# A change to a kernel

A Trainium2 kernel in Tile. Each change is traced through the code before it is run; then its result is given, and at the end why.

## The inputs

From the reference program:

~~~python
D_MODEL = 1024
BATCH = 1
SEQ = 512
DEPTH = 1
D_CONV = 1024
CONV_K = 31
D_RNN = 1280
LRU_HEADS = 16
LRU_BLOCK = D_RNN // LRU_HEADS
LRU_CONV_K = 4
LRU_C = 8.0
D_FF = ((int(math.ceil(8 * D_MODEL / 3)) + 255) // 256) * 256
IN_SPLITS = (2 * D_CONV, D_RNN, D_RNN, D_MODEL, D_MODEL)
D_IN = sum(IN_SPLITS)
EPS = 1e-6
kernel_name = "hybrid_conformer_conv_rglru_gated_block"
_drawn_inputs = setup_inputs
def setup_inputs(seed: int = 0) -> dict:
    key = jax.random.key(seed)
    ks = jax.random.split(key, 32)
    f32 = jnp.float32
    L = DEPTH
    def nrm(k, shape, fan_in, scale=1.0):
        return jax.random.normal(k, shape, f32) * (scale * fan_in ** -0.5)
    def small(k, shape, s=0.02):
        return jax.random.normal(k, shape, f32) * s
    x = jax.random.normal(ks[0], (BATCH, SEQ, D_MODEL), f32)
    a0 = jax.random.uniform(ks[16], (L, D_RNN), f32, 0.9, 0.999)
    lru_lambda = jnp.log(a0) - jnp.log1p(-a0)
    return {
        "x": x,
        "norm1_g": 1.0 + small(ks[1], (L, D_MODEL)),
        "w_in": nrm(ks[2], (L, D_MODEL, D_IN), D_MODEL),
        "b_in": small(ks[3], (L, D_IN)),
        "conv_dw_w": nrm(ks[4], (L, CONV_K, D_CONV), CONV_K),
        "conv_dw_b": small(ks[5], (L, D_CONV)),
        "conv_ln_g": 1.0 + small(ks[6], (L, D_CONV)),
        "conv_ln_b": small(ks[7], (L, D_CONV)),
        "conv_w_out": nrm(ks[8], (L, D_CONV, D_MODEL), D_CONV),
        "conv_b_out": small(ks[9], (L, D_MODEL)),
        "lru_conv_w": nrm(ks[10], (L, LRU_CONV_K, D_RNN), LRU_CONV_K),
        "lru_conv_b": small(ks[11], (L, D_RNN)),
        "lru_wa": nrm(ks[12], (L, LRU_HEADS, LRU_BLOCK, LRU_BLOCK), LRU_BLOCK),
        "lru_ba": small(ks[13], (L, D_RNN)),
        "lru_wx": nrm(ks[14], (L, LRU_HEADS, LRU_BLOCK, LRU_BLOCK), LRU_BLOCK),
        "lru_bx": small(ks[15], (L, D_RNN)),
        "lru_lambda": lru_lambda,
        "lru_w_out": nrm(ks[17], (L, D_RNN, D_MODEL), D_RNN),
        "w_mix_out": nrm(ks[18], (L, D_MODEL, D_MODEL), D_MODEL),
        "norm2_g": 1.0 + small(ks[19], (L, D_MODEL)),
        "ffn_w1": nrm(ks[20], (L, D_MODEL, D_FF), D_MODEL),
        "ffn_w3": nrm(ks[21], (L, D_MODEL, D_FF), D_MODEL),
        "ffn_w2": nrm(ks[22], (L, D_FF, D_MODEL), D_FF),
        "norm_f_g": 1.0 + small(ks[23], (D_MODEL,)),
    }
def setup_inputs(seed=0):
    import zlib
    import numpy as np
    out = dict(_drawn_inputs(seed))
    spreads = {}
    factors = {'norm1_g': 5.179,
     'b_in': 2.971,
     'conv_dw_b': 16.362,
     'conv_ln_g': 40.078,
     'conv_ln_b': 42.212,
     'conv_b_out': 30.379,
     'lru_conv_b': 11.073,
     'lru_ba': 41.321,
     'lru_bx': 35.742,
     'norm2_g': 16.303,
     'norm_f_g': 24.489}
    for name, (base, spread) in spreads.items():
        noise = np.random.default_rng([zlib.crc32(name.encode()), seed]).standard_normal(out[name].shape)
        drawn = base * np.exp(spread * noise) if base else spread * noise
        out[name] = __import__('jax').numpy.asarray(drawn.astype(out[name].dtype))
    for name, factor in factors.items():
        out[name] = (out[name] * factor).astype(out[name].dtype)
    return out
~~~

## The kernel

This version passes the check below. Parts that the changes do not touch are left out, as marked.

~~~python
from contextlib import ExitStack, nullcontext
import concourse.bass as bass
import concourse.tile as tile
from concourse import mybir
from concourse.masks import make_identity
from concourse._compat import with_exitstack
F32 = mybir.dt.float32
F32R = mybir.dt.float32r
AF = mybir.ActivationFunctionType
ALU = mybir.AluOpType
P = 128
T = 512
D = 1024
DC = 1024
DR = 1280
DF = 2816
KC = 31
KL = 4
EPS = 1e-6
LRU_C = 8.0
NH, HB = 16, 80
NT = T // P
ND = D // P
NR = DR // P
NF = DF // P
SLOTS, SHORT = 63, 5
RAW = 4
HL = 5
AHEAD = 4
BEHIND = 5
WARM = 13
PACK = HB // 2
ROWS_G = HB + PACK
MEAN_LAG, LAG = 9, 7
LANE_IN, LANE_OUT, XB_LAG, STEP_ROOM, LOAD_AHEAD, GATE_LAG = 3, 0, 1, 8.3, 2, 2
PIECES = 3
OUT_PIECES = {0: "1", 1: "111", 2: "01", 3: "11", 4: "111", 5: "101", 6: "111", 7: "111", 8: "101", 9: "101", 10: "100"}
SEVEN = (1, 2, 3, 4, 5, 6, 7, 8, 9, 10)
BEGUN, BEGUN_LATER = (1, 2), (3,)
SUMS_AT, SUMS_STEP, SUMS_LAG, STORE_LAG = 3, 3, 2, 2
STORED_LAG = 3
SUMS_DENSE, SUMS_OWN, SUMS_EACH = 22, 40, (56, 68)
F_LATE, F_AT, OUT_MIX, MIX_LATE_LAG, LATE_LAG = 2, 6, 1, 2, 8
OUT_IN = 0
KEPT = {2: 1, 3: 2, 4: 3, 5: 4, 6: 5, 7: 6, 8: 7, 9: 7, 10: 7}
ROWS = [
# ... lines 47 to 51 left out
def head_rows(h):
    c0, c1, out = HB * h, HB * h + HB, []
    while c0 < c1:
        n = min(c1, P * (c0 // P + 1)) - c0
        out.append((c0 // P, c0 % P, c0 - HB * h, n))
        c0 += n
    return out
@with_exitstack
def tile_block(ctx, tc, a, out):
    nc = tc.nc
    pool = lambda name, bufs, **k: ctx.enter_context(tc.tile_pool(name=name, bufs=bufs, **k))
# ... lines 63 to 68 left out
    def tiles(tag, bufs):
        p_ = pool(tag, bufs)
        return lambda name, dtype=F32: p_.tile([P, T], dtype, tag=tag, name=name)
    longt, shortt = tiles("long", SLOTS), tiles("short", SHORT)
    def pairt(name, dtype=F32R):
        return longt(f"{name}h", dtype), longt(f"{name}l", dtype)
    def bank(name):
        return psum.tile([P, T], F32, tag="mm", name=name)
    def bank2(name):
        return psum2.tile([P, T], F32, tag="cv", name=name)
    vec, act, pe, pool_e = nc.vector, nc.scalar, nc.tensor, nc.gpsimd
    newest = {}
    put_off = []
    def sub(eng, o, x, y):
        return eng.tensor_tensor(out=o, in0=x, in1=y, op=ALU.subtract)
    def split_to(h, l, full, eng, copy=act.copy):
        copy(h, full)
        if eng is None:
            put_off.append((l, full, h.bitcast(F32)))
            return h, l
        last = sub(eng, l, full, h.bitcast(F32))
        newest["sub" if eng is pool_e else "low"] = last.ins
        return h, l
    def first_parts(h, l, full):
        for cs in (slice(0, T), slice(T, 2 * T)):
            (pool_e if cs.start else vec).tensor_copy(h[:, cs], full[:, cs])
            newest["sub"] = sub(pool_e, l[:, cs], full[:, cs], h[:, cs].bitcast(F32)).ins
        return h, l
    def copy_halves(h, full):
        act.copy(h[:, :T], full[:, :T])
        act.copy(h[:, T:], full[:, T:])
    def lows_put_off(behind):
        while put_off:
            with tc.issue_after(behind):
                sub(vec, *put_off.pop(0))
    def split(name, full, eng, p_=None, copy=act.copy):
        p_ = p_ or pairt(name)
        return split_to(*p_, full, eng, copy)
    chunks = []
    held = {}
    emitted = [0]
    loaded_raw = {}
    def wchunk(key, src, kt, cols, where="hl", lo=pool_e, after=None):
        chunks.append((key, src, kt, cols, where, lo, after))
    def load_chunk(i):
        key, src, kt, cols = chunks[i][:4]
        raw = raws.tile([P, 1024], F32, tag="raw", name=f"raw_{key}")
        if i == 0:
            for k in range(0, kt, 4):
                nc.sync.dma_start(raw[:, k * cols : (k + 4) * cols].rearrange("p (k n) -> p k n", k=4), src[:, k : k + 4, :])
        elif callable(src):
            src(raw)
        else:
            newest["load"] = newest["any"] = nc.sync.dma_start(raw[:, : kt * cols].rearrange("p (k n) -> p k n", k=kt), src).ins
        loaded_raw[i] = raw
    def emit_chunk():
        key, src, kt, cols, where, lo, after = chunks[emitted[0]]
# ... lines 126 to 131 left out
        if where == "gate":
            hl = hls.tile([P, 2, 1024], F32R, tag="hl", name=f"hl_{key}")
# ... lines 134 to 136 left out
        elif where == "hl":
            hl = hls.tile([P, 2, 1024], F32R, tag="hl", name=f"hl_{key}")
            if emitted[0] == 1:
                h, l = first_parts(hl[:, 0, :n], hl[:, 1, :n], rv)
            else:
                h, l = split_to(hl[:, 0, :n], hl[:, 1, :n], rv, lo, act.copy if emitted[0] > 2 else copy_halves)
            held[key] = (h.rearrange("p (k n) -> p k n", k=kt), l.rearrange("p (k n) -> p k n", k=kt))
        else:
            held[key] = [
                split_to(longt(f"{key}h{i}", F32R), longt(f"{key}l{i}", F32R), rv[:, i * T : (i + 1) * T], lo)
                for i in range(2)
            ]
    def emit_to(n):
        while emitted[0] < min(len(chunks), n):
            emit_chunk()
    def weights(key, ahead=AHEAD):
        i = next(i for i, c in enumerate(chunks) if c[0] == key)
        emit_to(i + 1 + ahead)
        newest["at"] = i
        return held.pop(key)
    w_in = a["w_in"][0].rearrange("(k p) n -> p k n", p=P)
    def w_in_chunk(m):
        wchunk(f"in{m}", w_in[:, :, m * P : (m + 1) * P], ND, P, lo=vec if len(chunks) == 1 else pool_e)
    GLU, RX, RG, GA, GB = 0, 16, 26, 36, 44
    gate_view = lambda v: v.rearrange("p (g e m n) -> p g e m n", g=2, e=2, m=2)
    def gate_chunk(q):
        def load(raw):
            v = gate_view(raw[:, :640])
            for g, name in enumerate(("lru_wa", "lru_wx")):
                w = a[name][0, 2 * q : 2 * q + 2]
                nc.sync.dma_start(v[PACK:ROWS_G, g, :, 0, :], w.rearrange("h r c -> r h c"))
                nc.sync.dma_start(v[:PACK, g].rearrange("p e m n -> p (e m) n"), w.rearrange("h (m r) c -> r (h m) c", m=2))
        def below(rv, h):
            x, y_ = (gate_view(v)[:ROWS_G] for v in (rv, h))
            act.copy(y_[:, :, :, 0, :], x[:, :, :, 0, :])
            sub(pool_e, y_[:, :, :, 1, :], x[:, :, :, 0, :], y_[:, :, :, 0, :].bitcast(F32))
            newest["sub"] = pool_e.tensor_copy(y_[:PACK, :, :, 1, :], x[:PACK, :, :, 1, :]).ins
        wchunk(f"gate{q}", load, 1, 640, where="gate", after=below)
    ORDER = """u0 u1 rx0 rx1 gb0 rx2 u2 gb1 h0 rx3 h1 h2 u3 rx4 h3 u4 h4 gb2 h5 rx5 h6 rg0 rx6 h7 u5 rx7 h8 gb3 rg1 rg2 rx8 h9 h10 rg3 gb4 u6 h11 rx9 h12 u7 h13 gb5 rg4 rg5 rg6 ga0 gb6 h14 ga1 gb7 ga2 rg7 h15 ga3 rg8 ga4 ga5 rg9 ga6 ga7""".split()
    ORDER = [(t.rstrip("0123456789"), int(t.lstrip("abcdefghijklmnopqrstuvwxyz"))) for t in ORDER]
# ... lines 177 to 186 left out
    for j in range(8):
        for hf in range(2):
            wchunk(f"lo{j}_{hf}", lru_out[:, 5 * hf : 5 * hf + 5, j * P : (j + 1) * P], 5, P, lo=vec)
    conv_out = a["conv_w_out"][0].rearrange("(k p) n -> p k n", p=P)
    for j in [0, 4, 1, 5, 2, 6, 3, 7]:
        wchunk(f"co{j}", conv_out[:, :, j * P : (j + 1) * P], ND, P, lo=vec)
    dram = ctx.enter_context(tc.tile_pool(name="dram", bufs=1, space=bass.MemoryType.DRAM))
    IN_PLACE = ("t2", "t1", "t4", "t3")
    class Quartered:
        def __init__(self, name, w, kh, lo, parts=(), step=None, on_pool=(), put_off=()):
            self.name, self.w, self.kh = name, w, kh
            self.step = step or 1
            self.tile = lambda k, i: k + kh * i if self.step == 1 else 2 * k + i
            self.parts = {n: [None] * kh for n in parts}
            self.all_sums = [dram.tile([P, 4, T], F32, tag=f"{name}t_{k}", name=f"{name}t_{k}") for k in range(kh)]
            self.sums = {(n, k): self.all_sums[k][:, i, :] for i, n in enumerate(IN_PLACE) if n not in parts for k in range(kh)}
            self.at = {}
            def quarter(n, k):
                if n[0] == "t":
                    return self.sums[n, k]
                i, h = int(n[1]) - 1, int(n[2]) - 1
                return w[:, self.tile(k, i), h * T : (h + 1) * T]
            def chunk(key, of):
                def load(raw_t):
                    for i, q in enumerate(of):
                        nc.sync.dma_start(raw_t[:, i * T : (i + 1) * T], quarter(*q))
                for i, q in enumerate(of):
                    self.at[q] = (f"{name}{key}", i)
                wchunk(f"{name}{key}", load, len(of), T, lo=None if key in put_off else pool_e if key in on_pool else lo)
# ... lines 216 to 222 left out
        def order(self):
            return [self.tile(k, i) for k in range(self.kh) for i in range(2)]
        def get(self, k, *names, ahead=AHEAD):
            out = []
            for n in names:
                if n in self.parts:
                    out.append(self.parts[n][k])
                    continue
                key, i = self.at[n, k]
                if key not in self.loaded:
                    self.loaded[key] = weights(key, ahead)
                h, l = self.loaded[key]
                out.append((h[:, i, :], l[:, i, :]))
            return out
        loaded = {}
        def make_sums(self, k):
            q = [raws.tile([P, 1024], F32, tag="raw", name=f"{self.name}ws{k}_{i}") for i in range(2)]
            for i, v in enumerate(q):
                nc.sync.dma_start(v, self.w[:, self.tile(k, i), :])
# ... lines 242 to 258 left out
    KF = NF // 2
    f_sums = {k: dram.tile([P, 2, 2, 1024], F32, tag=f"fs{k}", name=f"fs{k}") for k in SEVEN}
    def f_quarter(n, k, w_, c0, c1):
        c, j = 4 * (int(n[1]) - 1), 2 * k + int(n[2]) - 1
        return w_[:, c + c0 : c + c1, j * P : (j + 1) * P]
    WHERE = {
# ... lines 265 to 267 left out
    def f_both(n, k, lo=vec):
        def load(raw_t):
            for i, w_ in enumerate((w1, w3)):
                if n[0] == "b":
                    src = f_quarter(n, k, w_, 0, 4)
                else:
                    c, e, _ = WHERE[n]
                    src = f_sums[k][:, i, int(c[1]), :].rearrange("p (k n) -> p k n", k=4)[:, :, e * P : (e + 1) * P]
                newest["any"] = nc.sync.dma_start(raw_t[:, i * T : (i + 1) * T].rearrange("p (k n) -> p k n", k=4), src).ins
        wchunk(f"f{n}_{k}", load, 8, P, lo=lo)
    def f_chunks(k, some=("b2", "t0", "t1")):
        for n in some:
            for i, w_ in enumerate((w1, w3)):
                if n == "b2":
                    src = w_[:, 4:8, 2 * k * P : 2 * (k + 1) * P]
                else:
                    src = f_sums[k][:, i, int(n[1]), :].rearrange("p (k n) -> p k n", k=4)
                wchunk(f"f{n}{i}_{k}", src, 4, 2 * P, lo=vec)
    def f_piece(k, i, c):
        quarters = (w1, w3)[i].rearrange("p (h n) c -> p n h c", n=2)[:, c, :, 2 * k * P : 2 * (k + 1) * P]
        return f"{k}_{i}_{c}", [quarters], f_sums[k][:, i].rearrange("p m (k c n) -> p c m k n", k=2, c=2)[:, c]
    def o_piece(k, c):
        four = outq.w.rearrange("p (k h) (e n) -> p h k e n", h=2, e=2)
        cs = slice(256 * c, 256 * c + 256)
        return f"o{k}_{c}", [four[:, h, k, :, cs] for h in range(2)], outq.all_sums[k][:, :, cs]
    def piece_load(name, halves, queue=nc.sync):
        raw = wsums.tile([P, 1024], F32, tag="wsum", name=f"fws{name}")
        n = 1024 // len(halves)
        for h, src in enumerate(halves):
            queue.dma_start(raw[:, h * n : h * n + n].rearrange("p (e n) -> p e n", n=256), src)
        return raw
    def piece_sums(raw, dest, eng):
        if len(dest.shape) == 4:
            of = raw.rearrange("p (h k e n) -> p h e k n", h=2, k=2, e=2)
        else:
            of = raw.rearrange("p (h e n) -> p h e n", h=2, e=2)
        q11, q12, q21, q22 = (of[:, h, e] for h in range(2) for e in range(2))
        sub(eng, q22, q22, q12)
        sub(eng, q12, q12, q11)
        eng.tensor_tensor(out=q11, in0=q22, in1=q11, op=ALU.add)
        sub(eng, q21, q21, q11)
    def piece_store(raw, dest, queue=nc.sync):
        if len(dest.shape) == 4:
            dest = dest.rearrange("p m k n -> p (m k) n")
        return queue.dma_start(dest, raw.rearrange("p (m n) -> p m n", n=256))
# ... lines 313 to 327 left out
                def sums(raw=raw, dest=dest, own=n >= SUMS_OWN):
                    with tc.issue_after(newest["sub"]):
                        piece_sums(raw, dest, pool_e)
                        if own:
                            piece_store(raw, dest, pool_e)
                            return
                    def stores():
                        with tc.issue_after(newest["load"]):
                            piece_store(raw, dest)
                    stores_due.append((emitted[0] + STORE_LAG, stores))
# ... lines 338 to 365 left out
    x2_kept = [[dram.tile([P, T], F32, tag=f"x2k{t}{h}", name=f"x2k{t}{h}") for h in range(2)] for t in range(NT)]
    n_rows = sum(n for _, n in ROWS)
    n_first = ROWS[0][1]
    par = consts.tile([P, n_rows], F32, name="par")
# ... lines 370 to 381 left out
    rowt = [longt(f"rows{b}") for b in range(row_at(n_rows - 1)[0] + 1)]
    heads_b = longt("rowsh")
    pool_e.memset(heads_b[: 2 * NH, :P], 0.0)
    def load_head_rows():
        for g, name in enumerate(("lru_ba", "lru_bx")):
            nc.sync.dma_start(heads_b[g * NH : (g + 1) * NH, :HB], a[name][0].rearrange("(h p) -> h p", p=HB))
    def load_rows(i, queue=nc.sync):
        lo, m, src = parts[i]
        b, r = row_at(lo)
        queue.dma_start(rowt[b][r : r + m, :P], src)
    x_nat = a["x"].rearrange("b (t p) d -> p (b t) d", p=P)
    wide = [wsums.tile([P, 1024], F32, tag="wsum", name=f"x{t}") for t in range(PIECES)]
    xt = [[w[:, :T], w[:, T:]] for w in wide] + [[longt(f"x{t}{h}") for h in range(2)] for t in range(PIECES, NT)]
    def load_x(t):
        if t < PIECES:
            nc.sync.dma_start(wide[t], x_nat[:, t, :])
            return
        for h in range(2):
            nc.sync.dma_start(xt[t][h], x_nat[:, t, h * T : (h + 1) * T])
    eps_t = consts.tile([P, 1], F32, name="eps_t")
    vec.memset(eps_t, EPS)
    warm = consts.tile([P, 1], F32, name="warm")
    act.activation(warm, eps_t, AF.Sqrt)
    first = [i for i, (lo, _, _) in enumerate(parts) if lo < n_first]
    for i in first:
        load_rows(i, nc.scalar)
    bh = consts.tile([HB, 2 * NH], F32, name="bh")
    ident = consts.tile([P, P], F32, name="ident")
    make_identity(nc, ident)
    ones = consts.tile([P, P], F32, name="ones")
    vec.memset(ones, 1.0)
    onesr = consts.tile([P, P], F32R, name="onesr")
    act.copy(onesr, ones)
    wp = bank2("warm")
    for _ in range(WARM):
        pe.matmul(wp[:, :P], ones, ones, start=True, stop=True)
    load_x(0)
    load_x(1)
    def rows_turned(c0, c1):
        pt = bank2(f"par_ps{c0}")
        for c in range(c0, c1, P):
            m = min(P, c1 - c)
            pe.transpose(pt[:, c - c0 : c - c0 + m], rowt[row_at(c)[0]][:m, :P], ident[:m, :m])
        at = T - 2 * NH
        if c0:
            pe.transpose(pt[:, at:], heads_b[: 2 * NH, :P], ident[: 2 * NH, : 2 * NH])
        (vec.tensor_copy if c0 else act.copy)(par[:, c0:c1], pt[:, : c1 - c0])
        if c0:
            act.activation(bh, pt[:HB, at:], AF.Copy, scale=0.5)
    def pc(name, i):
        return par[:, col[name] + i : col[name] + i + 1]
    def mm3(ps, ws, xs, lo_last=False):
        n = 3 * len(ws)
        i = 0
        three = [((wh, xh), (wh, xl), (wl, xh)) for (wh, wl), (xh, xl) in zip(ws, xs)]
        if lo_last:
            three = [q[:2] for q in three] + [q[2:] for q in three]
        for l, r in (q for qs in three for q in qs):
            pe.matmul(ps, l, r, start=i == 0, stop=i == n - 1)
            i += 1
    def w_tiles(key, kt, ahead=AHEAD):
        h, l = weights(key, ahead)
        return [(h[:, k, :], l[:, k, :]) for k in range(kt)]
    stats = consts.tile([P, 3 * NT, 3], F32, name="stats")
    n_stats = [0]
    def rstd_mean(ss):
        vec.tensor_scalar(out=ss[:, 0:1], in0=ss[:, 0:1], scalar1=1.0 / D, scalar2=EPS, op0=ALU.mult, op1=ALU.add)
    def rstd_begin(half, junk, mean=True):
        i = n_stats[0]
        n_stats[0] += 1
        ss, r = stats[:, i, :2], stats[:, i, 2:3]
        act.activation(junk, half, AF.Square, accum_out=ss[:, 0:1])
        if mean:
            rstd_mean(ss)
        return ss, r
    def rstd_end(begun, half, junk, invert=True):
        ss, r = begun
        act.activation(junk, half, AF.Square, accum_out=ss[:, 1:2])
        newest["root"] = act.activation(r, ss[:, 1:2], AF.Sqrt, scale=1.0 / D, bias=ss[:, 0:1]).ins
        if invert:
            vec.reciprocal(r, r)
        return r
    def rstd_of(halves, junk, between=None):
        begun = rstd_begin(halves[0], junk[0])
        if between:
            between()
        return rstd_end(begun, halves[1], junk[1])
    def turn_half(name, rows, gname, dest, hf, bk, some):
        cs = slice(hf * 256, hf * 256 + 256)
        for c in some:
            ps = bk[c % len(bk)](f"{name}{hf}{c}")
            for t in range(2):
                src = rows[2 * hf + t][c // 4][:, (c % 4) * P : (c % 4 + 1) * P]
                pe.transpose(ps[:, t * P : (t + 1) * P], src, ident)
            g = pc(gname, c)
            h, l = (v[:, cs] for v in dest[c])
            last_h = act.activation(h, ps[:, :256], AF.Copy, scale=g)
            last = vec.scalar_tensor_tensor(out=l, in0=ps[:, :256], scalar=g, in1=h.bitcast(F32), op0=ALU.mult, op1=ALU.subtract)
        return last_h.ins, last.ins
    def spot(c, ps):
        return ((c % 4, c // 4 * 256), ((0, 1, 2, 0, 3, 4, 5, 3)[c], c in (3, 7) and 256))[len(ps) == 6]
    def turn_rows(t, ps, half=None):
        some = (range(ND), (0, 3, 1, 2, 4, 7, 5, 6))[len(ps) == 6]
        for c in some if half is None else some[4 * half : 4 * half + 4]:
            b, at = spot(c, ps)
            at += P * (t % 2)
            pe.transpose(ps[b][:, at : at + P], xt[t][c // 4][:, (c % 4) * P : (c % 4 + 1) * P], ident)
    def turned_parts(hf, ps, some=range(ND)):
        cs = slice(hf * 256, hf * 256 + 256)
        for c in some:
            g = pc("norm1_g", c)
            b, at = spot(c, ps)
            p_ = ps[b][:, at : at + 256]
            h, l = (v[:, cs] for v in h1p[c])
            act.activation(h, p_, AF.Copy, scale=g)
            vec.scalar_tensor_tensor(out=l, in0=p_, scalar=g, in1=h.bitcast(F32), op0=ALU.mult, op1=ALU.subtract)
    def parts_of(pair_tiles, cs=slice(0, T)):
        return [(h[:, cs], l[:, cs]) for h, l in pair_tiles]
    h1p = [pairt(f"h1{c}") for c in range(ND)]
    def half_sum(t):
        i = n_stats[0]
        n_stats[0] += 1
        ss, r = stats[:, i, :2], stats[:, i, 2:3]
        vec.tensor_tensor_reduce(out=shortt(f"n1j{t}1"), in0=xt[t][1], in1=xt[t][1], scale=1.0 / D, scalar=EPS, op0=ALU.mult, op1=ALU.add, accum_out=ss[:, 1:2])
        return ss, r
    def root(t, begun):
        ss, r = begun
        act.activation(shortt(f"n1j{t}0"), xt[t][0], AF.Square, accum_out=ss[:, 0:1])
        act.activation(r, ss[:, 0:1], AF.Sqrt, scale=1.0 / D, bias=ss[:, 1:2])
        return r
    def first_sums(t):
        return root(t, half_sum(t))
    def scale_half(t, h, r, on_act=False):
        if on_act:
            act.activation(xt[t][h], xt[t][h], AF.Copy, scale=r)
        else:
            vec.tensor_scalar(out=xt[t][h], in0=xt[t][h], scalar1=r, scalar2=None, op0=ALU.mult)
    HALVES = [slice(0, 256), slice(256, 512)]
    EARLY = 2
    EARLY_IN = [(GLU + j + 8 * o) for j in range(EARLY) for o in range(2)]
    early = []
    def early_first(between):
        m = EARLY_IN[0]
        early.append((m, w_tiles(f"in{m}", ND, 0), bank(f"z{m}")))
        _, ws, ps = early[0]
        order = [(0, 0), (0, 1), (1, 0), (0, 2), (1, 1), (0, 3), (1, 2), (2, 0), (2, 1), (2, 2), (0, 4), (2, 3), (1, 3), (0, 5)]
        order += [(1, 4), (0, 6), (1, 5), (2, 4), (0, 7), (2, 5), (2, 6), (1, 6), (2, 7), (1, 7)]
        xs = parts_of(h1p, HALVES[0])
        for n, (m, c) in enumerate(order):
            (wh, wl), (xh, xl) = ws[c], xs[c]
            l, r = ((wh, xh), (wh, xl), (wl, xh))[m]
            pe.matmul(ps[:, HALVES[0]], l, r, start=n == 0, stop=n == len(order) - 1)
            if n == 0:
                between()
    def early_mm(i, hf):
        m = EARLY_IN[i]
        if hf == 0:
            early.append((m, w_tiles(f"in{m}", ND, 0), bank(f"z{m}")))
        _, ws, ps = early[i]
        mm3(ps[:, HALVES[hf]], ws, parts_of(h1p, HALVES[hf]), lo_last=hf == 0)
    def early_whole(i):
        m = EARLY_IN[i]
        early.append((m, w_tiles(f"in{m}", ND, 0), bank(f"z{m}")))
        mm3(early[i][2], early[i][1], parts_of(h1p), lo_last=True)
    ET = mybir.EngineType
    with tc.manual_schedule(engines={ET.PE, ET.Activation, ET.DVE, ET.SP, ET.Pool}):
        turned = [(bank if q < 5 else bank2)(f"tx0{q}") for q in range(6)]
        r0 = first_sums(0)
        vec.reciprocal(r0, r0)
        r1 = first_sums(1)
        scale_half(0, 0, r0)
        turn_rows(0, turned, 0)
        scale_half(0, 1, r0, True)
        rows_turned(0, n_first)
        vec.reciprocal(r1, r1)
        scale_half(1, 0, r1)
        turn_rows(1, turned, 0)
        emit_to(1)
        scale_half(1, 1, r1)
        turn_rows(0, turned, 1)
        load_chunk(1)
        load_x(2)
        load_x(3)
        load_chunk(2)
        load_chunk(3)
        turned_parts(0, turned, range(4))
        early_first(lambda: (turn_rows(1, turned, 1), turned_parts(0, turned, range(4, ND))))
        r2 = half_sum(2)
        emit_to(2)
        root(2, r2)
        early_mm(1, 0)
        vec.reciprocal(r2[1], r2[1])
        junk = [shortt(f"n1j3{h}") for h in range(2)]
        r3 = rstd_begin(xt[3][0], junk[0])
        for h in range(2):
            scale_half(2, h, r2[1])
        turned = [(bank2, bank)[q // 2](f"tx1{q}") for q in range(4)]
        turn_rows(2, turned)
        r3 = rstd_end(r3, xt[3][1], junk[1])
        for h in range(2):
            scale_half(3, h, r3)
        emit_to(3)
        load_head_rows()
        for i in range(len(parts)):
            if i not in first:
                load_rows(i)
        turn_rows(3, turned)
        emit_to(4)
        turned_parts(1, turned)
        early_mm(2, 0)
        early_mm(0, 1)
        rows_turned(n_first, n_rows)
        for m, n in ((GLU, 16), (GB, 8)):
            cols = par[:, col["b_in"] + m : col["b_in"] + m + n]
            act.activation(cols, cols, AF.Copy, scale=0.5)
        for i in (1, 2):
            early_mm(i, 1)
        early_whole(3)
    h1 = parts_of(h1p)
    sm = consts.tile([P, 4, NR], F32, name="sm")
    c4, c8 = (consts.tile([P, NR], F32, name=n) for n in ("c4", "c8"))
    def decay_rates():
        lam = par[:, col["lru_lambda"] : col["lru_lambda"] + NR]
        ps = bank("sm")
        neg, ab, inv, po = (ps[:, i * NR : i * NR + NR] for i in range(4))
        lo, e, s, s2 = (sm[:, i, :] for i in range(4))
        vec.tensor_scalar(out=neg, in0=lam, scalar1=-1.0, scalar2=None, op0=ALU.mult)
        vec.tensor_tensor(out=ab, in0=lam, in1=neg, op=ALU.max)
        vec.tensor_scalar(out=lo, in0=neg, scalar1=0.0, scalar2=None, op0=ALU.max)
        act.activation(e, ab, AF.Exp, scale=-1.0)
        act.activation(inv, e, AF.Copy, bias=2.0)
        vec.reciprocal(inv, inv)
        vec.tensor_tensor(out=s, in0=inv, in1=e, op=ALU.mult)
        act.activation(s2, s, AF.Square)
        n_terms = 9
        act.activation(po, s2, AF.Copy, scale=1.0 / (2 * n_terms - 1))
        for k in range(n_terms - 2, 0, -1):
            vec.scalar_tensor_tensor(out=po, in0=po, scalar=1.0 / (2 * k + 1), in1=s2, op0=ALU.add, op1=ALU.mult)
        vec.scalar_tensor_tensor(out=po, in0=po, scalar=1.0, in1=s, op0=ALU.add, op1=ALU.mult)
        vec.scalar_tensor_tensor(out=po, in0=po, scalar=2.0, in1=lo, op0=ALU.mult, op1=ALU.add)
        vec.tensor_scalar(out=c8, in0=po, scalar1=-LRU_C / 2, scalar2=None, op0=ALU.mult)
        vec.tensor_scalar(out=c4, in0=po, scalar1=-LRU_C / 4, scalar2=None, op0=ALU.mult)
    def b_in(m):
        return pc("b_in", m)
    ready = {m: ps for m, _, ps in early}
    def in_mm(m):
        if m in ready:
            return ready.pop(m)
        ws = w_tiles(f"in{m}", ND, 0)
        ps = bank(f"z{m}")
        mm3(ps, ws, h1)
        return ps
# ... lines 634 to 636 left out
    def dw(c, s):
        return pc("conv_dw_w", (KC - 1 - s) * 8 + c)
    def conv_lane(k):
        for c in range(k, 8, 2):
# ... lines 641 to 646 left out
            for s in range(1, KC):
                vec.scalar_tensor_tensor(out=acc[:, s:], in0=u[c][:, : T - s], scalar=dw(c, s), in1=acc[:, s:], op0=ALU.mult, op1=ALU.add)
                yield True
            if len(ended) == 1:
                total.append(longt("lnmt"))
            if ended:
                vec.tensor_tensor(out=total[0], in0=total[0] if len(ended) > 1 else ended[0], in1=acc, op=ALU.add)
            ended.append(u[c])
            yield len(ended) > 1
            for _ in range(LANE_OUT):
                yield False
            act.copy(u[c], acc)
            yield False
    def column_mean(name, tot, scale):
        ps = bank2(f"{name}p")
        for i, v in enumerate(tot):
            pe.matmul(ps, onesr, v, start=i == 0, stop=i == 1)
        act.activation(ps, ps, AF.Copy, scale=scale)
        return ps
    def conv_norm():
        tot = split("lnms", total[0], vec)
        yield True
        for _ in range(MEAN_LAG):
            yield True
        mean = column_mean("lnm", tot, 1.0 / DC)
        yield True
        tot = bank2("lnvt")
        for c in range(8):
            sub(vec, u[c], u[c], mean)
            q = tot if c == 0 else shortt(f"sq{c}")
            act.activation(q, u[c], AF.Square)
            yield True
            if c:
                vec.tensor_tensor(out=tot, in0=tot, in1=q, op=ALU.add)
                yield True
        tot = split("lnvs", tot, vec)
        yield True
        for _ in range(LAG):
            yield True
        rs = column_mean("lnv", tot, 1.0 / DC)
        act.activation(rs, rs, AF.Sqrt, bias=eps_t)
        vec.reciprocal(rs, rs)
        for _ in range(6):
            yield True
        for c in range(8):
            vec.tensor_tensor(out=u[c], in0=u[c], in1=rs, op=ALU.mult)
            yield True
            act.activation(u[c], u[c], AF.Silu, scale=pc("conv_ln_g", c), bias=pc("conv_ln_b", c))
            un.append(split(f"un{c}", u[c], vec))
            yield True
    lanes += [conv_lane(0), conv_lane(1)]
    norm = conv_norm()
    def beside_one():
        for _ in range(4 * len(lanes)):
            lane = lanes.pop(0)
            made = next(lane, None)
            if made is not None:
                lanes.append(lane)
            if made:
                return True
            if not lanes:
                break
        return not lanes and next(norm, False)
    def run_beside(n):
        for _ in range(n):
            if not beside_one():
                break
            room[0] -= 1
    def later(steps, after=0):
        held_back.append([at_step[0] + after, steps])
# ... lines 717 to 729 left out
    def stt(cost=1, **k):
        room[0] -= cost
        return vec.scalar_tensor_tensor(**k)
    def tt(cost=1, **k):
        room[0] -= cost
        return vec.tensor_tensor(**k)
    def step(base, j):
        ps = in_mm(base + j)
        at_step[0] += 1
        room[0] = min(room[0], 0) + STEP_ROOM
        return ps
    def end_step():
        load_ahead()
        run_due()
        cast_ahead()
        run_beside(int(max(room[0], 0)))
    def move(f, *args):
        f(*args)
        yield 0
    def glu(j, pv, pg):
        act.activation(pv, pv, AF.Identity, scale=0.5, bias=b_in(GLU + j))
        sg = shortt(f"sg{j}")
        act.activation(sg, pg, AF.Tanh, scale=0.5, bias=b_in(GLU + 8 + j))
        yield 0
        uj = longt(f"u{j}")
        stt(out=uj, in0=sg, scalar=1.0, in1=pv, op0=ALU.add, op1=ALU.mult)
        u.append(uj)
    xb, xbp = {}, {}
    def rx(j, ps):
        act.activation(ps, ps, AF.Identity, bias=b_in(RX + j))
        o = longt(f"xb{j}")
        lw = lambda s: pc("lru_conv_w", (KL - 1 - s) * NR + j)
        act.activation(o, ps, AF.Identity, scale=lw(0), bias=pc("lru_conv_b", j))
# ... lines 763 to 796 left out
    def heads(h, banks):
        for g, ps in enumerate(banks):
            t = longt(f"tg{h}_{g}")
            act.activation(t[:HB], ps[:HB], AF.Tanh, scale=0.5, bias=bh[:, g * NH + h : g * NH + h + 1])
            later(move(turn_back, h, g, t), 1)
            yield 0
    def turn_back(h, g, t):
        for tl, r, o, n in head_rows(h):
            if (tl, g) not in turned_back:
                turned_back[tl, g] = longt(f"th{tl}_{g}")
            nc.sync.dma_start(turned_back[tl, g][r : r + n, :], t[o : o + n, :])
            rows_back[tl] = rows_back.get(tl, 0) + n
            if rows_back[tl] == 2 * P:
                later(gates(tl), GATE_LAG)
    head_chunk = [None]
    def head_mms(h):
        if h % 2 == 0:
            head_chunk[0] = gate_view(weights(f"gate{h // 2}", 0))
        assert h in gathered
        banks = []
        for g in range(2):
            ps = bank(f"g{h}_{g}")
            for m in range(2):
                pe.matmul(ps[:HB], head_chunk[0][:ROWS_G, g, h % 2, m, :], ext[h][m][:ROWS_G], start=m == 0, stop=m == 1)
            banks.append(ps)
        return banks
    def gates(j):
        th, i_ = (turned_back.pop((j, g)) for g in range(2))
        r_ = bank(f"gr{j}")
        A = longt(f"ea{j}")
# ... lines 827 to 839 left out
    def cast_ahead():
        to = min(newest["at"] + AHEAD, emitted[0] + 2)
        emit_to(to)
    def load_ahead():
        at = newest["at"] + AHEAD
        for i in range(at, at + LOAD_AHEAD):
            if i < len(chunks) and i not in loaded_raw and i >= emitted[0]:
                load_chunk(i)
    rec, scanned = {}, []
    def recur(j):
        A, m2 = rec.pop(j)
        mu = bank(f"mu{j}")
        act.activation(mu, m2, AF.Sqrt, scale=-0.0625)
        yield 0
        yield 0
        yield 0
        tt(out=mu, in0=xb[j], in1=mu, op=ALU.mult)
        yield 0
        room[0] -= 2
        vec.tensor_tensor_scan(xb[j], A, mu, 0.0, op0=ALU.mult, op1=ALU.add)
        scanned.append(j)
    sgb, sga = [None] * 8, [None] * 8
    def sig(base, j, ps, dest, name):
        dest[j] = longt(f"{name}{j}")
        act.activation(dest[j], ps, AF.Sigmoid, bias=b_in(base + j))
        yield 0
    def half_sig(j, ps):
        sgb[j] = longt(f"sgb{j}")
        act.activation(sgb[j], ps, AF.Tanh, scale=0.5, bias=b_in(GB + j))
        yield 0
# ... lines 870 to 873 left out
        act.activation(ps, ps, AF.Gelu_apprx_tanh, bias=b_in(RG + j))
# ... lines 875 to 918 left out
        ps = bank(f"yb{j}")
        mm3(ps, ws, y)
        vec.scalar_tensor_tensor(out=sgb[j], in0=sgb[j], scalar=1.0, in1=ps, op0=ALU.add, op1=ALU.mult)
# ... lines 922 to 927 left out
    add = lambda o, x, y: vec.tensor_tensor(out=o, in0=x, in1=y, op=ALU.add)
    LO, HI = HALVES
    class Sevenfold:
        def __init__(self, q, lag=0, behind=False):
            self.lag, self.kept, self.behind = lag, 0, behind
            self.q, self.uv, self.ops, self.waiting = q, [], [], []
            self.name, self.kh = q.name, q.kh
        def tile(self, j, make):
            k, i = (j % self.kh, j // self.kh) if self.q.step == 1 else divmod(j, 2)
            if i == 0:
                self.uv.append((longt(f"{self.name}u{k}"), longt(f"{self.name}v{k}")))
            for dst, cs in zip(self.uv[k], HALVES):
                make(cs, dst[:, HALVES[i]])
            if i:
                self.waiting.append((k, *self.uv[k]))
                self.release(self.kept)
        def release(self, keep=0):
            while len(self.waiting) > keep:
                self.pair(*self.waiting.pop(0))
        def pair(self, k, ua, va):
            n = self.name
            u_ = split(f"{n}us{k}", ua, vec)
            s1 = shortt(f"{n}s1{k}")[:, LO]
            add(s1, va[:, LO], va[:, HI])
            sp = longt(f"{n}s1p{k}", F32R)
            split_to(sp[:, LO], sp[:, HI], s1, vec)
            e = longt(f"{n}e{k}")
            sub(vec, e[:, HI], ua[:, LO], va[:, LO])
            sub(vec, va[:, LO], s1, ua[:, LO])
            sub(vec, e[:, LO], ua[:, HI], va[:, LO])
            self.ops.append((u_, sp, e, va))
        def product(self, banks, i, x_, w_, start, stop, again=False, cs=slice(0, T)):
            (xh, xl), (wh, wl) = x_, w_
            ts = slice(i * P, (i + 1) * P)
            for n, (l_, r_) in enumerate(((xh, wh), (xh, wl), (xl, wh))):
                pe.matmul(banks[i][:, cs], l_[:, ts], r_[:, cs], start=start and n == 0, stop=stop and n == 2, skip_group_check=again)
        def run(self, sums, begun, end):
# ... lines 965 to 968 left out
            def split_late():
                k = len(late)
                if k < kh:
                    late.append((split(f"{n}eb{k}", self.ops[k][2], vec), split(f"{n}vb{k}", self.ops[k][3], vec)))
# ... lines 973 to 989 left out
            def second(k, wb22, wt2, wt3):
                e, va = late[k]
                todo = [(r7, quarter(e, HI), wt3), (r1, quarter(va, LO), wt2), (r2, quarter(e, LO), wb22)]
                ends = k == kh - 1
                order = [(r, i) for i in range(2) for r in (1, 2)] + [(0, 0), (0, 1)] if ends else [(r, i) for r in range(3) for i in range(2)]
                for r, i in order:
                    self.product(todo[r][0], i, *todo[r][1:], r != 1 and k == 0, ends, r == 1)
            def third(i, ks, closing=kh - 1, cs=slice(0, T), banks=None, opening=None):
                for k in ks:
                    self.product(banks or r1, i, quarter(late[k][1], HI), *get(k, "t4"), k == opening, k == closing, not banks, cs)
# ... lines 1000 to 1012 left out
    for n, j in enumerate(mixq.order()):
        ws = w_tiles(f"co{j}", ND)
        ps = bank(f"ya{j}")
        mm3(ps, ws, un)
        o = sga[j]
        vec.scalar_tensor_tensor(out=o, in0=ps, scalar=pc("conv_b_out", j), in1=o, op0=ALU.add, op1=ALU.mult)
        m7.tile(j, lambda cs, dst: add(dst, o[:, cs], yb[j][:, cs]))
# ... lines 1020 to 1033 left out
    f_full = []
    def full(dst, c, cs):
        newest["full"] = pool_e.tensor_tensor(out=dst, in0=h2p[c][0][:, cs].bitcast(F32), in1=h2p[c][1][:, cs].bitcast(F32), op=ALU.add).ins
    def mix_end(second, plus, r1, r2, r7, third):
        made = []
        def store():
            with tc.issue_after(newest["any"]):
                piece_store(*made.pop(0))
# ... lines 1042 to 1047 left out
        def scale(t, i, r):
            newest["scaled"] = vec.tensor_scalar(out=sc[t][i], in0=x2[t][i], scalar1=r, scalar2=None, op0=ALU.mult).ins
        def scaled(t, h, some=(0, 1)):
            r = rstd_end(begun[t], x2[t][h], sc[t][h])
            for i in range(2):
                if i in some:
                    scale(t, i, r)
                nc.sync.dma_start(x2_kept[t][i][:, :], x2[t][i])
            return r
# ... lines 1057 to 1096 left out
    def due_sums():
        while sums_due:
            with tc.issue_after(newest["now"]), tc.issue_after(newest["low"]):
                piece_sums(*sums_due.pop(), vec)
# ... lines 1101 to 1114 left out
    def ffn_out(j, p1, p3):
        s_ = shortt(f"si{j}")
        act.activation(s_, p1, AF.Silu)
        def make(cs, dst):
            newest["now"] = vec.tensor_tensor(out=dst, in0=s_[:, cs], in1=p3[:, cs], op=ALU.mult).ins
        o7.tile(j, make)
# ... lines 1121 to 1124 left out
    def f_inputs():
        for k in range(4):
# ... lines 1127 to 1136 left out
            for n, p_, cs in (("s1", s12, LO), ("s2", s12, HI), ("s3", s34, LO), ("s4", s34, HI)):
                f_in[n].append(tuple(v[:, cs] for v in p_))
    def f_product(k, got, ps, x_, w_, again=False, ahead=AHEAD, between=None):
        both = w_ == "b11" or k in BEGUN + BEGUN_LATER and w_ not in ("t2", "t1")
        n, e, first = WHERE.get(w_, (None,) * 3)
# ... lines 1142 to 1162 left out
    def out_of(c, dst):
        act.activation(c[:, LO], c[:, LO], AF.Silu)
        newest["now"] = vec.tensor_tensor(out=dst, in0=c[:, LO], in1=c[:, HI], op=ALU.mult).ins
    class Seven:
        def __init__(self, k):
            self.k, self.got, self.c21 = k, {}, None
            self.uv = longt(f"ou{k}"), longt(f"ov{k}")
        def half(self, bank_2=bank2, between=None, **kw):
            k = self.k
            self.r1, self.r2 = bank(f"fr1_{k}"), bank_2(f"fr2_{k}")
            f_product(k, self.got, self.r1, "a11", "b11", **kw)
            if not between:
                self.copy()
            f_product(k, self.got, self.r2, "a12", "b21", between=between, **kw)
        def copy(self):
            self.c11 = shortt(f"c11_{self.k}")
            act.copy(self.c11, self.r1)
        def first(self):
            add(self.c11, self.r2, self.c11)
            out_of(self.c11, self.uv[0][:, LO])
        def fourth(self, c):
            if c == 0:
                self.t4, self.r4 = weights(f"ft4_{self.k}", 0), bank(f"fr4_{self.k}")
            xh, xl = f_in["a22"][c]
            for i in range(2):
                h, l = (v[:, 4 * i + c, :] for v in self.t4)
                for m, (lw, rx_) in enumerate(((h, xh), (h, xl), (l, xh))):
                    pe.matmul(self.r4[:, HALVES[i]], lw, rx_, start=not (i or c or m), stop=bool(i and c == 3 and m == 2), skip_group_check=True)
        def fourth_end(self):
            self.c21 = longt(f"c21_{self.k}")
            act.copy(self.c21, self.r4)
# ... lines 1194 to 1245 left out
        turned = turn(3)
# ... lines 1247 to 1286 left out
    def loads(k):
        o7.release(max(len(o7.waiting) - 1, 0))
        out_step(("or", k))
        if 2 <= k < 10:
            t, h = divmod(k - 2, 2)
            nc.sync.dma_start(x2[t][h], x2_kept[t][h][:, :])
        elif k == 10:
            assert not out_todo and out_at == [None, None]
            for h in range(2):
                nc.sync.dma_start(gf[h], a["norm_f_g"][h * T : (h + 1) * T].partition_broadcast(P))
    def finish(t):
        o = [shortt(f"of{t}{i}") for i in range(2)]
        def scaled(i):
            vec.tensor_tensor(out=o[i], in0=x2[t][i], in1=gf[i], op=ALU.mult)
        def between():
            for i in range(2):
                scaled(i)
        r = rstd_of(x2[t], [bank2(f"jk{t}{i}") for i in range(2)], between)
        vec.tensor_scalar(out=o[1], in0=o[1], scalar1=r, scalar2=None, op0=ALU.mult)
        act.activation(o[0], o[0], AF.Copy, scale=r)
        for i in (1, 0):
            nc.sync.dma_start(o_nat[:, t, i * T : (i + 1) * T], o[i])
    def finish_both(plus, r1, third, ks):
        split = ks[-2]
        to = lambda cs, b_: add(x2[3][0][:, cs], b_[:, cs], x2[3][0][:, cs])
        with tc.manual_schedule(engines={ET.PE, ET.Activation, ET.DVE, ET.SP}):
# ... lines 1313 to 1345 left out
            nc.scalar.dma_start(o_nat[:, 3, T:], o[3][1])
    def out_end(second, plus, r1, r2, r7, third):
        kh, hold = outq.kh, 5
        second()
# ... lines 1350 to 1365 left out
_INS = [
# ... lines 1367 to 1371 left out
_OUTS = [((1, T, D), "float32")]
def kernel(**inputs):
# ... lines 1374 to 1380 left out
    for name in _INS:
        arr = _np.ascontiguousarray(inputs[name])
        arrays[f"in_{name}_dram"] = arr
        args[name] = nc.dram_tensor(f"in_{name}_dram", arr.shape, _mybir.dt.from_np(arr.dtype), kind="ExternalInput").ap()
    outs = [
        nc.dram_tensor(f"out_{i}_dram", shape, _mybir.dt.from_np(_np.dtype(dtype)), kind="ExternalOutput").ap()
# ... lines 1387 to 1393 left out
~~~

## The check

Each version is built for the chip and then run in the instruction-level simulator with its race detector on. The run must end, and the outputs must be finite and agree with the reference within bounds. A version can fail by a data race, a semaphore race, a deadlock, NaN or inf, wrong values, a read of memory that it has not written, or a refusal by the build. The simulator fills memory that was never written with NaN and refuses most reads of bytes that still belong to an earlier tile. Tile gives a tile its slot at its first write; tiles of one tag take their slots in the order in which the code first writes them, while other ready work may be reordered; a deadlock over slots is found when the kernel is built.

## Change 1, to the kernel above

~~~diff
--- before.py
+++ after.py
@@ -89,14 +89,18 @@
         last = sub(eng, l, full, h.bitcast(F32))
         newest["sub" if eng is pool_e else "low"] = last.ins
         return h, l
+    first_steps = []
     def first_parts(h, l, full):
-        for cs in (slice(0, T), slice(T, 2 * T)):
-            (pool_e if cs.start else vec).tensor_copy(h[:, cs], full[:, cs])
+        def cast(cs):
+            vec.tensor_copy(h[:, cs], full[:, cs])
+        def low(cs):
             newest["sub"] = sub(pool_e, l[:, cs], full[:, cs], h[:, cs].bitcast(F32)).ins
+        for f in (cast, low):
+            first_steps.append([lambda f=f, cs=cs: f(cs) for cs in (slice(0, T), slice(T, 2 * T))])
         return h, l
     def copy_halves(h, full):
         act.copy(h[:, :T], full[:, :T])
-        act.copy(h[:, T:], full[:, T:])
+        pool_e.tensor_copy(h[:, T:], full[:, T:])
     def lows_put_off(behind):
         while put_off:
             with tc.issue_after(behind):
@@ -486,7 +490,7 @@
             b, at = spot(c, ps)
             at += P * (t % 2)
             pe.transpose(ps[b][:, at : at + P], xt[t][c // 4][:, (c % 4) * P : (c % 4 + 1) * P], ident)
-    def turned_parts(hf, ps, some=range(ND)):
+    def turned_parts(hf, ps, some=range(ND), between={}):
         cs = slice(hf * 256, hf * 256 + 256)
         for c in some:
             g = pc("norm1_g", c)
@@ -495,6 +499,19 @@
             h, l = (v[:, cs] for v in h1p[c])
             act.activation(h, p_, AF.Copy, scale=g)
             vec.scalar_tensor_tensor(out=l, in0=p_, scalar=g, in1=h.bitcast(F32), op0=ALU.mult, op1=ALU.subtract)
+            for f in between.get(c, ()):
+                f()
+    def norm_sum(c):
+        h, l = (v[:, HALVES[0]].bitcast(F32) for v in h1p[c])
+        hn = shortt(f"hn{c}")[:, HALVES[0]]
+        vec.tensor_tensor(out=hn, in0=h, in1=l, op=ALU.add)
+        return hn
+    def norm_scale(c, hn, by):
+        vec.tensor_tensor(out=hn, in0=hn, in1=by, op=ALU.mult)
+        act.copy(h1p[c][0][:, HALVES[0]], hn)
+    def norm_low(c, hn):
+        h, l = (v[:, HALVES[0]] for v in h1p[c])
+        sub(vec, l, hn, h.bitcast(F32))
     def parts_of(pair_tiles, cs=slice(0, T)):
         return [(h[:, cs], l[:, cs]) for h, l in pair_tiles]
     h1p = [pairt(f"h1{c}") for c in range(ND)]
@@ -520,25 +537,26 @@
     EARLY = 2
     EARLY_IN = [(GLU + j + 8 * o) for j in range(EARLY) for o in range(2)]
     early = []
-    def early_first(between):
+    def early_first():
         m = EARLY_IN[0]
         early.append((m, w_tiles(f"in{m}", ND, 0), bank(f"z{m}")))
         _, ws, ps = early[0]
-        order = [(0, 0), (0, 1), (1, 0), (0, 2), (1, 1), (0, 3), (1, 2), (2, 0), (2, 1), (2, 2), (0, 4), (2, 3), (1, 3), (0, 5)]
-        order += [(1, 4), (0, 6), (1, 5), (2, 4), (0, 7), (2, 5), (2, 6), (1, 6), (2, 7), (1, 7)]
+        order = [(0, 0), (0, 1), (0, 2), (1, 0), (0, 3), (1, 1), (0, 4), (0, 5), (2, 0), (1, 2), (2, 1), (0, 6), (2, 2), (1, 3)]
+        order += [(0, 7), (2, 3), (1, 4), (1, 5), (2, 4), (2, 5), (1, 6), (2, 6), (2, 7), (1, 7)]
         xs = parts_of(h1p, HALVES[0])
         for n, (m, c) in enumerate(order):
             (wh, wl), (xh, xl) = ws[c], xs[c]
             l, r = ((wh, xh), (wh, xl), (wl, xh))[m]
             pe.matmul(ps[:, HALVES[0]], l, r, start=n == 0, stop=n == len(order) - 1)
-            if n == 0:
-                between()
     def early_mm(i, hf):
         m = EARLY_IN[i]
         if hf == 0:
             early.append((m, w_tiles(f"in{m}", ND, 0), bank(f"z{m}")))
         _, ws, ps = early[i]
         mm3(ps[:, HALVES[hf]], ws, parts_of(h1p, HALVES[hf]), lo_last=hf == 0)
+    def early_scaled(i, by):
+        z = early[i][2][:, HALVES[0]]
+        vec.tensor_tensor(out=z, in0=z, in1=by, op=ALU.mult)
     def early_whole(i):
         m = EARLY_IN[i]
         early.append((m, w_tiles(f"in{m}", ND, 0), bank(f"z{m}")))
@@ -548,29 +566,28 @@
         turned = [(bank if q < 5 else bank2)(f"tx0{q}") for q in range(6)]
         r0 = first_sums(0)
         vec.reciprocal(r0, r0)
-        r1 = first_sums(1)
-        scale_half(0, 0, r0)
-        turn_rows(0, turned, 0)
-        scale_half(0, 1, r0, True)
+        turn_rows(0, turned)
         rows_turned(0, n_first)
-        vec.reciprocal(r1, r1)
-        scale_half(1, 0, r1)
-        turn_rows(1, turned, 0)
+        s1 = half_sum(1)
+        turn_rows(1, turned)
         emit_to(1)
-        scale_half(1, 1, r1)
-        turn_rows(0, turned, 1)
+        casts, lows = first_steps
+        casts[0]()
+        lows[0]()
+        lows[1]()
         load_chunk(1)
         load_x(2)
         load_x(3)
         load_chunk(2)
         load_chunk(3)
-        turned_parts(0, turned, range(4))
-        early_first(lambda: (turn_rows(1, turned, 1), turned_parts(0, turned, range(4, ND))))
+        turned_parts(0, turned, between={0: casts[1:]})
+        early_first()
+        emit_to(2)
+        r1 = root(1, s1)
         r2 = half_sum(2)
-        emit_to(2)
         root(2, r2)
+        vec.reciprocal(r2[1], r2[1])
         early_mm(1, 0)
-        vec.reciprocal(r2[1], r2[1])
         junk = [shortt(f"n1j3{h}") for h in range(2)]
         r3 = rstd_begin(xt[3][0], junk[0])
         for h in range(2):
@@ -580,22 +597,42 @@
         r3 = rstd_end(r3, xt[3][1], junk[1])
         for h in range(2):
             scale_half(3, h, r3)
-        emit_to(3)
+        vec.reciprocal(r1, r1)
+        spread = longt("rspread")
+        for t, r in enumerate((r0, r1)):
+            vec.tensor_scalar(out=spread[:, t * P : (t + 1) * P], in0=ones, scalar1=r, scalar2=None, op0=ALU.mult)
         load_head_rows()
         for i in range(len(parts)):
             if i not in first:
                 load_rows(i)
+        emit_to(3)
         turn_rows(3, turned)
-        emit_to(4)
+        rp = bank("rp")
+        for t in range(2):
+            pe.transpose(rp[:, t * P : (t + 1) * P], spread[:, t * P : (t + 1) * P], ident)
         turned_parts(1, turned)
         early_mm(2, 0)
+        by = longt("by")[:, HALVES[0]]
+        act.copy(by, rp[:, HALVES[0]])
+        emit_to(4)
         early_mm(0, 1)
+        hn = {}
+        for c in range(ND + 1):
+            if c < ND:
+                hn[c] = norm_sum(c)
+                norm_scale(c, hn[c], by)
+            if c:
+                norm_low(c - 1, hn[c - 1])
+            if c == 4:
+                early_scaled(0, by)
+        early_mm(1, 1)
         rows_turned(n_first, n_rows)
         for m, n in ((GLU, 16), (GB, 8)):
             cols = par[:, col["b_in"] + m : col["b_in"] + m + n]
             act.activation(cols, cols, AF.Copy, scale=0.5)
-        for i in (1, 2):
-            early_mm(i, 1)
+        early_scaled(1, by)
+        early_mm(2, 1)
+        early_scaled(2, by)
         early_whole(3)
     h1 = parts_of(h1p)
     sm = consts.tile([P, 4, NR], F32, name="sm")
~~~

### Trace

1. The hunks, in order.
 - `first_parts`: the cast and the low-part subtraction of chunk 0 become four closures in `first_steps`. Buffers: the first `hl` tile (tag "hl") and a "raw" tile. All casts go to VectorE, all subtractions to GpSimd.
 - `copy_halves`: the second half moves from ScalarE to GpSimd.
 - `turned_parts`: gains `between`, callbacks after a given column c.
 - New `norm_sum`, `norm_scale`, `norm_low`: use "short" tiles `hn{c}` and rewrite `h1p[c]` columns 0:256.
 - `early_first`: loses its callback and gets a new matmul order. New `early_scaled` multiplies PSUM `z` columns 0:256 by `by`.
 - Scheduled block, first part: x rows 0 and 1 are transposed unscaled; the closures are called; `r1` is computed later.
 - Scheduled block, second part: "long" tiles `spread` and `by`, a bank `rp`, the normalising loop and the scalings.

2. `first_parts` data. With T = 512, `first_steps` receives two lists. The loop `for f in (cast, low)` appends `[cast(0:512), cast(512:1024)]` first and `[low(0:512), low(512:1024)]` second. The lambdas bind `f=f, cs=cs` as defaults, so late binding does not mix them up. Is `first_steps` filled when it is unpacked? `emit_to(1)` precedes `casts, lows = first_steps`. The counter's increment is in the left-out part of `emit_chunk`; the test `emitted[0] == 1`, and the loads that `load_chunk` splits for `i == 0`, fit chunk 0 being the one that takes this branch. On that reading the two lists exist at the unpacking.

3. Order of the four calls. The block runs `casts[0]()`, `lows[0]()`, `lows[1]()`, and later `turned_parts(0, turned, between={0: casts[1:]})`.
 - `casts[0]`: VectorE writes h[:, 0:512] from raw.
 - `lows[0]`: GpSimd writes l[:, 0:512] = full − h[:, 0:512]. The read has its writer just before it.
 - `lows[1]`: GpSimd writes l[:, 512:1024] = full − h[:, 512:1024].
 - `casts[1]`: VectorE writes h[:, 512:1024], after column c = 0 of `turned_parts`.
 Who writes h[:, 512:1024] before `lows[1]` reads it? `emit_chunk` takes `hl` fresh from `hls.tile(...)` and passes `hl[:, 0, :n]` and `hl[:, 1, :n]` to `first_parts`, which now writes nothing itself. The printed branch has no other writer. In the old code each trip did the copy and then the subtraction; here the second copy comes after the second subtraction in the program.

4. Might scheduling repair this? Tile derives dependencies from the order in which the code issues accesses. `lows[1]` comes first as a reader and `casts[1]` later as a writer of the same bytes, so the recorded relation makes the write wait for the read, not the reverse. The block is also under `tc.manual_schedule` for Pool and DVE. Nothing moves the cast ahead, and the two are ordered, so this is no data race. The subtraction reads 512 fp32 columns (2 KiB per partition) that nobody has written.

5. What do those bytes hold? This is the first tile of tag "hl", so with five slots its slot has no previous `hl` tile; the bytes are memory never written, which the simulator fills with NaN. l[:, 512:1024], the low parts of k = 4..7 for `in0`, would be NaN as well, and `early_first` feeds them as `wl` in entries (2, 4) to (2, 7). The origin remains the read of unwritten bytes.

6. `copy_halves` on GpSimd: SBUF to SBUF, no PSUM operand. Its reader, the subtraction in `split_to`, comes after it in program order, so the same question closes well here.

7. Unscaled path. `h1p` columns 0:256 hold g·x for rows 0 and 1 without 1/rms. `early_first`, `early_mm(1, 0)` and `early_mm(2, 0)` use these. `spread` is `ones` times r per partition; its transposes give `rp[i, j] = r_j` for j in 0:256, and `by` copies that. `early_scaled` for i = 0, 1, 2 multiplies exactly those three half results, each once. `early_whole(3)` follows the norm loop and reads normalised parts. Is anything scaled twice or not at all? By this count, no.

8. Norm loop. c = 0: `hn0` made, scaled, h rewritten. c = 1: the same for 1, then `norm_low(0)`. c = 4: also `early_scaled(0, by)`. c = 8: only `norm_low(7)`. At most two `hn` tiles are live, against SHORT = 5. The rewrites of `h1p` follow `early_mm(2, 0)`, their last unscaled reader, in program order.

9. Banks. `early_scaled(0)` writes half of a bank that `early_mm(0, 1)` wrote earlier; the accesses are in one tile and the code orders them. `early_mm(0, 1)` opens a group on columns 256:512: the Trainium skill's PSUM page says `first_mm` clears bits over the bank and not data, so columns 0:256 keep the finished product. The pool sizes stand in left-out lines; `rp` adds one bank to z0, z8, tx12 and tx13 before z1, and z9 comes after `turned_parts(1)` frees its inputs. No cycle is visible.

10. Operands: `by` is SBUF and `z` is PSUM, so VectorE has one PSUM input. `early_first`'s new order has 24 distinct (m, c) entries: eight of m = 0, eight of m = 1, eight of m = 2. `s1` is written by `half_sum(1)` before `root(1, s1)`, and r1 is inverted before `spread`.

11. Weighing. The only fault met is `lows[1]()` ahead of `casts[1]`, certain on every schedule and among the earliest Pool instructions. It can surface as a refused read of unwritten memory, or as the NaN that such a read yields; the read comes first. The forecast is a failure by reading memory never written, with NaN as the second candidate.

Verdict before the run: it reads memory that it has not written, or goes out of bounds (chance of passing: 3 in 100).

### Result

The version read memory that it had not written, or went out of bounds.

~~~text
RuntimeError: Attempt to read data for sbuf tensor hl_in0_213 (id: 45) accessed memory that's uninitialized
~~~

## Trying a fix

Steps 3 to 5 found it. The tensor `hl_in0_213` is the `hl` tile of chunk 0 (`in0`), whose columns 512:1024 `lows[1]()` reads ahead of `casts[1]`. A repair must issue that subtraction after its cast, as the callbacks at column 0 can.

~~~diff
--- before.py
+++ after.py
@@ -575,5 +575,4 @@
         casts[0]()
         lows[0]()
-        lows[1]()
         load_chunk(1)
         load_x(2)
@@ -581,5 +580,5 @@
         load_chunk(2)
         load_chunk(3)
-        turned_parts(0, turned, between={0: casts[1:]})
+        turned_parts(0, turned, between={0: casts[1:] + lows[1:]})
         early_first()
         emit_to(2)
~~~

Both halves of the high part now have their writer before the subtraction that reads them, and both low halves are written before `early_first` uses them. GpSimd waits for a VectorE cast behind column 0, which depends on nothing later in GpSimd's order. Chunks 0 to 3 should take the four raw slots, so the later read adds no slot cycle. The remaining risk is a fault in the unscaled path or a PSUM bank count that the early stop hid. Chance of passing: 88 in 100.

The patched version passed the check.

The run confirms that the subtraction of columns 512:1024 only needed its cast issued first; the patched version was not run on a chip. The patch cures the fault and adds no order beyond that dependency. It gives up the early place of `lows[1]`, which now follows column 0 of `turned_parts`. The forecast's four raw slots rest on `RAW = 4`, whose use in the pool is left out. Its remaining risk named a PSUM bank count that the early stop hid; a deadlock over slots is found when the kernel is built, and the failed version had been built before it stopped in the simulator, so that stop could not hide one.

## Why change 1 failed

The rule is that Tile orders a read only behind writes already issued; a write issued later is made to wait for the read and supplies nothing to it. It follows from how Tile records accesses in program order. Before the change each trip of the loop in `first_parts` issued the copy and then the subtraction.

By the code's order a chip would be harmed too: the low parts for k = 4 to 7 would be computed from whatever bytes lay there, and `early_first` feeds them to the matmul (not run).

The trace in hindsight. The forecast was right. Step 3 decided it, by asking who writes `h[:, 512:1024]` before `lows[1]` reads it; step 4 rightly showed that scheduling would not move the cast ahead.

Step 5's "with five slots its slot has no previous `hl` tile" takes `HL = 5`, whose use in the pool is left out; the result settles that the bytes were uninitialized. Step 2 rested on the left-out increment in `emit_chunk`; the tensor name in the message bears it out. Step 9 rested on unseen pool sizes; the patched version keeps the same banks, so that doubt is settled for the check.

To carry over. When a helper's work is split into closures that are called later, list the calls in the order issued and check that each half's writer is called before its reader, since Tile orders a read only behind writes already issued.
